# A change to a kernel

A Trainium2 kernel in raw Bass. Each change is traced through the code before it is run; then its result is given, and at the end why.

## The inputs

From the reference program:

~~~python
D_MODEL = 1024
BATCH = 1
SEQ = 2048
DEPTH = 1
DEC_BATCH = 8
DEC_SEQ = 8
PAST_LEN = 4096
PAGE_SIZE = 128
HD = 64
N_ATT_HEADS = D_MODEL // 128
ATT_WIDTH = N_ATT_HEADS * HD
MLSTM_HEADS = 4
MLSTM_WIDTH = D_MODEL - ATT_WIDTH
MLSTM_HD = MLSTM_WIDTH // MLSTM_HEADS
ROT_DIM = HD // 4
ROPE_THETA = 500000.0
DILATED = ((128, 1), (512, 4), (2048, 16))
MAX_WINDOW = 2048
BLOCK = 128
CONV_W = 4
CHUNK = 128
D_FF = 4 * D_MODEL
EPS = 1e-6
IN_SIZES = (ATT_WIDTH, ATT_WIDTH, ATT_WIDTH, 2 * MLSTM_WIDTH, MLSTM_WIDTH, MLSTM_WIDTH, 2 * MLSTM_HEADS)
IN_COLS = sum(IN_SIZES)
IN_SPLITS = tuple(int(s) for s in np.cumsum(IN_SIZES)[:-1])
kernel_name = 'dilated_swa_mlstm_hybrid_step'
_drawn_inputs = setup_inputs
def setup_inputs(seed: int = 0) -> dict:
    key = jax.random.key(seed)
    ks = jax.random.split(key, 20)
    nrm = jax.random.normal
    wb = min(MAX_WINDOW, PAST_LEN)
    f_bias = jnp.linspace(3.0, 6.0, MLSTM_HEADS, dtype=jnp.float32)[None, :] + 0.1 * nrm(ks[9], (DEPTH, MLSTM_HEADS))
    i_bias = 0.1 * nrm(ks[10], (DEPTH, MLSTM_HEADS))
    return {
        'x_prompt': nrm(ks[0], (BATCH, SEQ, D_MODEL), jnp.float32),
        'x_sample': nrm(ks[1], (DEC_BATCH, DEC_SEQ, D_MODEL), jnp.float32),
        'cache_win_k': nrm(ks[2], (DEPTH, DEC_BATCH, wb, N_ATT_HEADS, HD), jnp.float32),
        'cache_win_v': nrm(ks[3], (DEPTH, DEC_BATCH, wb, N_ATT_HEADS, HD), jnp.float32),
        'state_conv': nrm(ks[4], (DEPTH, DEC_BATCH, CONV_W - 1, 2 * MLSTM_WIDTH), jnp.float32),
        'state_C': 0.2 * nrm(ks[5], (DEPTH, DEC_BATCH, MLSTM_HEADS, MLSTM_HD, MLSTM_HD), jnp.float32),
        'state_n': 0.2 * nrm(ks[6], (DEPTH, DEC_BATCH, MLSTM_HEADS, MLSTM_HD), jnp.float32),
        'state_m': jax.random.uniform(ks[7], (DEPTH, DEC_BATCH, MLSTM_HEADS), jnp.float32, 0.0, 4.0),
        'norm1_g': 1.0 + 0.01 * nrm(ks[8], (DEPTH, D_MODEL)),
        'w_in': nrm(ks[11], (DEPTH, D_MODEL, IN_COLS)) * D_MODEL ** -0.5,
        'b_gate': jnp.concatenate([i_bias, f_bias], axis=-1),
        'w_conv': nrm(ks[12], (DEPTH, CONV_W, 2 * MLSTM_WIDTH)) * CONV_W ** -0.5,
        'b_conv': 0.01 * nrm(ks[13], (DEPTH, 2 * MLSTM_WIDTH)),
        'mh_norm_g': 1.0 + 0.01 * nrm(ks[14], (DEPTH, MLSTM_WIDTH)),
        'w_out': nrm(ks[15], (DEPTH, D_MODEL, D_MODEL)) * D_MODEL ** -0.5,
        'norm2_g': 1.0 + 0.01 * nrm(ks[16], (DEPTH, D_MODEL)),
        'w_up': nrm(ks[17], (DEPTH, D_MODEL, D_FF)) * D_MODEL ** -0.5,
        'w_down': nrm(ks[18], (DEPTH, D_FF, D_MODEL)) * D_FF ** -0.5,
        'norm_f_g': 1.0 + 0.01 * nrm(ks[19], (D_MODEL,)),
    }
def setup_inputs(seed=0):
    import zlib
    import numpy as np
    out = dict(_drawn_inputs(seed))
    spreads = {}
    factors = {'norm1_g': 2.942,
     'mh_norm_g': 45.689,
     'norm2_g': 32.355,
     'norm_f_g': 32.677,
     'b_conv': 8.0}
    for name, (base, spread) in spreads.items():
        noise = np.random.default_rng([zlib.crc32(name.encode()), seed]).standard_normal(out[name].shape)
        drawn = base * np.exp(spread * noise) if base else spread * noise
        out[name] = __import__('jax').numpy.asarray(drawn.astype(out[name].dtype))
    for name, factor in factors.items():
        out[name] = (out[name] * factor).astype(out[name].dtype)
    return out
~~~

## The kernel

This version passes the check below. Parts that the changes do not touch are left out, as marked.

~~~python
import numpy as np
import concourse.bass as bass
from concourse import mybir
from contextlib import ExitStack
F32 = mybir.dt.float32
F32R = mybir.dt.float32r
BF16 = mybir.dt.bfloat16
ALU = mybir.AluOpType
ACT = mybir.ActivationFunctionType
AX = mybir.AxisListType
P = 128
D = 1024
KC = D // P
SEQ = 2048
DEC_B, DEC_T = 8, 8
NS = DEC_B * DEC_T
NT = SEQ + NS
TILES = SEQ // P + 1
ROWS = TILES * P
H, HD = 8, 64
AW = H * HD
ROT = HD // 4
MH, MD = 4, 128
MW = MH * MD
# ... lines 25 to 27 left out
NEG = -1.0e30
NCH = SEQ // P
QK, KK, VK, OB, VB = range(5)
CONVW = 4
FRONT = 3 * KC * 512 + 2 * D + 2 * (4 + 8 * P) + 2 * (8 * P + NS)
SHARED_AT = FRONT
REC_AT = SHARED_AT + 2184
# ... lines 35 to 38 left out
class Chain:
    def __init__(self, eng, sem):
        self.eng, self.sem, self.n, self.moved = eng, sem, 0, 0
    def mark(self, ins):
        ins.then_inc(self.sem, 1)
        self.n += 1
# ... lines 45 to 51 left out
class _ChainLoop:
    def __init__(self, chain, trips, per):
        self.chain, self.trips, self.per = chain, trips, per
# ... lines 55 to 66 left out
class Norm:
    def __init__(self, nc, sem, tag, rows_of, xb, xn, small, gain, hi, lo, tr, ident):
        self.nc, self.rows_of, self.xb, self.xn, self.small, self.gain = nc, rows_of, xb, xn, small, gain
        self.hi, self.lo, self.tr, self.ident = hi, lo, tr, ident
        self.x_in = [sem(f"{tag}_x_in{s}") for s in range(2)]
        self.ssq, self.var, self.root, self.xn_ready, self.turned, self.hi_ready, self.lo_ready = (
            sem(f"{tag}_{n}") for n in ("ssq", "var", "root", "xn", "turned", "hi", "lo"))
    def load(self, sp, T, s, first):
        if not first:
            sp.wait_ge(self.xn_ready, T - 1)
        sp.dma_start(self.xb[:, s], self.rows_of(T)).then_inc(self.x_in[s], 16)
# ... lines 78 to 128 left out
    def sync_group(self, sp, n, between=None):
# ... lines 130 to 164 left out
    def pe_group(self, pe, n, after=None):
# ... lines 166 to 177 left out
        ins = nc.tensor.matmul(out, al, bh, start=False, stop=(k == n - 1))
# ... lines 179 to 188 left out
        ins = nc.tensor.matmul(out, a, bl, start=False, stop=(k == n - 1))
# ... lines 190 to 192 left out
def project(K):
    nc, sem = K.nc, K.sem
# ... lines 195 to 199 left out
    with ExitStack() as ctx:
        def sb(name, shape, dt=F32):
            return ctx.enter_context(nc.sbuf_tensor("p1_" + name, shape, dt))
        hT_hi = sb("hT_hi", [P, KC, 9 * P], F32R)
        hT_lo = sb("hT_lo", [P, KC, 9 * P], F32R)
        def front(name, at, shape, dt=F32):
            return K.place("p1_" + name, at, shape, dt)
# ... lines 207 to 217 left out
        small = sb("small", [P, 2, 8])
# ... lines 219 to 250 left out
        norm = Norm(nc, sem, "p1", lambda T: xv[T], xb, xn, small, gain, hT_hi, hT_lo,
# ... lines 252 to 267 left out
        def _(sp):
            def load_first():
                sp.dma_start(first_raw[:].rearrange("p k c -> p (k c)"), K.w_qk[0]).then_inc(wq_in, 16)
            def constants():
                sp.dma_start(gain[:], K.norm1_g.partition_broadcast(P)).then_inc(gain_in, 16)
# ... lines 273 to 277 left out
            def load_tile(x):
                n, src = x // 2, K.win[KK] if x % 2 else K.proj[QK]
                rows = src[P * n:P * (n + 1)]
                if x % 2:
                    rows = rows.rearrange("(e u) c -> u e c", u=16)
                sp.dma_start(staged[:, x], rows).then_inc(staged_in, 16)
# ... lines 284 to 725 left out
class GateTables:
# ... lines 727 to 730 left out
    def __init__(self, K, sb, bank):
        self.K, self.bank = K, bank
        R = self.R
        self.t = {n: sb("gt_" + n, [R, P]) for n in ("ig", "fg", "mag", "soft", "lf", "b", "u", "U", "g", "ng", "mt",
                                                     "w_in", "e_mt", "w_T", "ones")}
        col = sb("gt_col", [R, 8])
        self.MP, self.NGT, self.WTI, self.MN = (col[:, k:k + 1] for k in range(4))
        self.ends = sb("gt_ends", [MH, 2, NCH])
        self.msc = sb("gt_msc", [MH, NCH + 1])
        names = ("own", "pad", "gates_in", "ends_out", "ends_in", "m_out", "m_in", "ng_out",
                 "tabs_out", "fin", "act_step", "wti_in")
        self.s = {n: K.sem("gt_" + n) for n in names}
        self.ends_dram = K.dram("gate_ends", (2, self.RP))
        self.mprev_dram = K.dram("gate_mprev", (self.RP,))
        self.tab_dram = K.dram("gate_tab", (4, self.RS, DEC_T))
        self.wti_dram = K.dram("gate_wti", (R,))
# ... lines 747 to 756 left out
        K, s, t = self.K, self.s, self.t
# ... lines 758 to 763 left out
        K, nc, s, t = self.K, self.K.nc, self.s, self.t
# ... lines 765 to 771 left out
    def sync_m(self, sp):
        K, nc, s = self.K, self.K.nc, self.s
        RP = self.RP
        with nc.allow_non_contiguous_dma(reason="a few words"):
            sp.wait_ge(s["own"], self.M_DONE)
            sp.dma_start(self.mprev_dram.rearrange("(c h) -> h c", h=MH), self.msc[:, 0:NCH]).then_inc(s["m_out"], 16)
            sp.wait_ge(s["m_out"], 16)
            sp.dma_start(self.MP[0:RP, :], self.mprev_dram.rearrange("(r a) -> r a", a=1)).then_inc(s["m_in"], 16)
            sp.dma_start(K.o["m_prompt"].rearrange("a b (h c) -> (a b h) c", c=1), self.msc[:, NCH:NCH + 1]).then_inc(s["fin"], 16)
    def sync_weights(self, sp):
        K, nc, s, t = self.K, self.K.nc, self.s, self.t
        RP = self.RP
        with nc.allow_non_contiguous_dma(reason="a few words"):
# ... lines 785 to 790 left out
            sp.dma_start(K.wti[:], self.wti_dram.partition_broadcast(P)).then_inc(s["wti_in"], 16)
    def sync_sample(self, sp):
        K, nc, s, t = self.K, self.K.nc, self.s, self.t
        RP, R = self.RP, self.R
        with nc.allow_non_contiguous_dma(reason="a few words"):
            sp.dma_start(K.ng_sample, t["ng"][RP:R, 0:DEC_T]).then_inc(s["fin"], 16)
# ... lines 797 to 811 left out
        own = self.own = Chain(act, s["act_step"])
# ... lines 813 to 816 left out
        A, s, t, own = self.K.nc.scalar.activation, self.s, self.t, self.own
# ... lines 818 to 822 left out
        own.mark(A(self.WTI, self.MP, ACT.Exp, bias=self.NGT))
# ... lines 824 to 839 left out
    def dve_gates(self, dve):
# ... lines 841 to 844 left out
        chain.mark(v.tensor_scalar(t["ng"][:], t["g"][:], -1.0, None, ALU.mult))
        chain.link(v.tensor_tensor(t["mt"][:], t["b"][:], t["g"][:], ALU.add))
        chain.link(v.tensor_copy(self.NGT, t["ng"][:, P - 1:P]))
        assert chain.n == self.G_DONE
        chain.link(v.tensor_copy(self.MN, t["mt"][:, P - 1:P]))
        assert chain.n == self.LAST
    def dve_tables(self, dve, taken):
        K, s, RP = self.K, self.s, self.RP
# ... lines 853 to 860 left out
class Slots:
    BANKS = 4
    FIRST = 3
    def __init__(self):
        self.sets = []
        for n in range(NCH):
            for a in range(3):
                blocks = 1 if a == 2 or (n if a == 0 else n % 4) == 0 else 2
                for y in range(blocks):
                    self.sets.append((n, a, y, blocks, y == blocks - 1))
        self.count = len(self.sets)
        span = self.count - self.FIRST
        self.at = {}
        for q in range(4 * NCH):
            self.at.setdefault(self.FIRST + q * span // (4 * NCH), []).append(("S", "x", "in", "c")[q % 4] + str(q // 4))
        self.slot_of = {piece: g for g, pieces in self.at.items() for piece in pieces}
        order = []
        for g in range(self.count + 1):
            for piece in self.at.get(g, ()):
                order += self.groups(piece)
            if g:
                order += self.values(g - 1)
            if g < self.count:
                order += [("pt", g, 0), ("pt", g, 1)]
        self.place = {group: k for k, group in enumerate(order)}
        self.taken, counts = {}, {"a": 0, "d": 0}
        for group in order:
            by = "a" if group[0] == "x" or (group[0] == "pt" and (group[2] == 0 or self.busy(group[1]))) else "d"
            counts[by] += 1
            self.taken[group] = (by, counts[by])
        self.order = order
# ... lines 892 to 920 left out
def mix_prompt(K):
    nc, sem = K.nc, K.sem
    HW = HD + 2
    HV = HD + 1
    VW = MD + 1
    T = Slots()
    with ExitStack() as ctx:
        def sb(name, shape, dt=F32):
            return ctx.enter_context(nc.sbuf_tensor("mx_" + name, shape, dt))
        C = K.C
        staged = K.place("mx_staged", 0, [P, 2 * NCH, AW])
        later = [12 * AW]
        def front(name, *shape):
# ... lines 934 to 943 stand in the diff
        mk = sb("mk", [P, 5, P])
        top = sb("top", [P, 2, H])
        maskT = sb("maskT", [P, P])
        mq = sb("mq", [P, 2, MH, P])
        mkk = sb("mkk", [P, 2, MH, P])
# ... lines 949 to 955 stand in the diff
        hh, sq, hg, gs = front("hh", MH, MD), front("sq", MH, MD), front("hg", MH, MD), front("gs", MW)
        hb = front("hb", 2, MH, MD)
        sm = sb("sm", [P, 10, MH])
        sc = [ctx.enter_context(nc.psum_tensor(f"mx_sc{i}", [P, 2, 512], F32)) for i in range(2)]
        rot = [ctx.enter_context(nc.psum_tensor(f"mx_rot{i}", [P, 512], F32)) for i in range(4)]
        opening = [sc[0][:, 0], sc[0][:, 1], sc[1][:, 0], sc[1][:, 1]] + [r[:] for r in rot]
        s = {n: sem("mx_" + n) for n in (
            "staged_turned", "q_out", "k_out", "mk_in", "fills", "masked",
            "scores", "maxes", "exps", "made", "taken_a", "taken_d", "gain_in",
            "arg", "wm", "recip", "hh", "sq", "ms", "rms", "scale", "hg", "gs", "hb", "own", "pool_own", "next_in")}
        taken = {"a": s["taken_a"], "d": s["taken_d"]}
        v_in = [sem(f"mx_v_in{a}") for a in range(3)]
        q_ready = [sem(f"mx_q_ready{a}") for a in range(3)]
# ... lines 969 to 976 stand in the diff
        def queries(t, a, n):
            if a == 0:
                return t[P * n:P * (n + 1)]
            if a == 1:
                return t[0:SEQ].rearrange("(b p r) c -> r b p c", p=P, r=4)[n // 4, n % 4]
            return t[0:SEQ].rearrange("(p r) c -> r p c", r=16)[n]
        def keys(t, a, n):
            if a == 0:
                return [(slice(0, P), t[P * n:P * (n + 1)].rearrange("(e u) c -> u e c", u=16))]
            if a == 1:
                i, j = n // 4, n % 4
                return [(slice(32 * x, 32 * (x + 1)),
                         t[512 * j + P * x:512 * j + P * (x + 1)].rearrange("(e w r) c -> r w e c", w=4, r=4)[i]) for x in range(4)]
            return [(slice(0, P), t[0:SEQ].rearrange("(p r) c -> r p c", r=16)[n])]
# ... lines 991 to 1007 left out
        def _(sp):
            def load_v(a, n):
                for r, src in keys(K.win[VK], a, n):
                    sp.dma_start(v_raw[a][r], src).then_inc(v_in[a], 16)
            def load_ml(m):
                p, t = m % 2, slice(m * P, (m + 1) * P)
                sp.dma_start(mq[:, p], qkt[0:MH, :, t].rearrange("h p t -> p h t")).then_inc(qkv_in[p], 16)
                sp.dma_start(mkk[:, p], qkt[MH:2 * MH, :, t].rearrange("h p t -> p h t")).then_inc(qkv_in[p], 16)
                sp.dma_start(vx[:, p, :, 0:MD], K.proj[VB, t, :].rearrange("p (h d) -> p h d", h=MH)).then_inc(qkv_in[p], 16)
                sp.dma_start(ob[:, p], K.proj[OB, t, :]).then_inc(qkv_in[p], 16)
            def load_gb(m):
                p = m % 2
                sp.dma_start(gb[:, p], K.ng_rows[MH * m:MH * (m + 1), :].partition_broadcast(P)).then_inc(gb_in[p], 16)
# ... lines 1021 to 1028 left out
            sp.dma_start(mhg[:], K.ins["mh_norm_g"].partition_broadcast(P)).then_inc(s["gain_in"], 16)
            for a in range(3):
                for n in range(LEAD[a]):
                    sp.wait_ge(v_ready[a], n + 1)
                    load_v(a, n + 1)
            for g in range(T.count + 6):
                for m in T.pieces(g - 1, "c"):
                    if m + 2 < NCH:
# ... lines 1037 to 1039 left out
                        load_gb(m + 2)
                if 2 <= g < T.count + 2 and T.sets[g - 2][4]:
                    n, a = T.sets[g - 2][0:2]
                    after(sp, T.taken[T.values(g - 2)[-1]])
                    sp.dma_start(queries(K.parts[a], a, n), part[a][:, n % 2].rearrange("p h c -> p (h c)")).then_inc(part_out[a][n % 2], 16)
# ... lines 1045 to 1050 stand in the diff
                    load_sample_rows(K, sp, s["next_in"])
                for m in T.pieces(g - 5, "in"):
                    sp.wait_ge(s["hb"], m + 1)
# ... lines 1054 to 1064 stand in the diff
            own = Chain(pool, s["pool_own"])
            own.mark(g_.memset(maskT[:], 0.0))
            for a in range(3):
                own.mark(g_.memset(vh[a][:, :, :, HD:HV], 1.0))
            own.wait()
            own.link(g_.affine_select(out=maskT[:], in_=maskT[:], compare_op=ALU.is_ge, fill=NEG, base=0,
                                      pattern=[[1, P]], channel_multiplier=-1))
            def values_in(a, n):
# ... lines 1073 to 1075 left out
                g_.tensor_copy(vh[a][:, n % 2, :, 0:HD], v_raw[a][:].rearrange("p (h d) -> p h d", h=H)).then_inc(v_ready[a], 1)
            def arguments(m):
# ... lines 1078 to 1080 left out
                g_.tensor_tensor(arg[:], gb[:, p], maskT[:].rearrange("p (a t) -> p a t", a=1).broadcast_to([P, MH, P]),
                                 ALU.add).then_inc(s["arg"], 1)
# ... lines 1083 to 1093 left out
            pool.wait_ge(s["q_out"], NCH)
# ... lines 1095 to 1098 left out
            for g in range(T.count + 6):
                for m in T.pieces(g - 1, "in"):
# ... lines 1101 to 1106 left out
                    g_.tensor_tensor(gs[:], ob[:, m % 2], mhg[:], ALU.mult).then_inc(s["gs"], 1)
# ... lines 1108 to 1112 left out
                if 2 <= g < T.count + 2 and T.sets[g - 2][4]:
                    n, a = T.sets[g - 2][0:2]
                    if n + LEAD[a] < NCH:
                        values_in(a, n + LEAD[a])
                if g < T.count and T.sets[g][1] and T.sets[g][2] == 0 and T.sets[g][0] + 1 < NCH:
                    queries_in(T.sets[g][1], T.sets[g][0] + 1)
                for m in T.pieces(g - 2, "S"):
                    if m + 1 < NCH:
                        arguments(m + 1)
                for m in T.pieces(g - 4, "in"):
                    pool.wait_ge(s["hg"], m + 1)
                    pool.wait_ge(s["scale"], m + 1)
                    if m >= 2:
                        pool.wait_ge(hb_out[m % 2], 16 * (m // 2))
                    g_.tensor_tensor(hb[:, m % 2], hg[:], bc(sm[:, 8]), ALU.mult).then_inc(s["hb"], 1)
        @block.scalar
        def _(act):
            A = nc.scalar.activation
            nc.scalar.preload_act_table_set(LN_EXP)
            for n in range(NCH):
# ... lines 1133 to 1144 left out
            def weights(m):
                act.wait_ge(s["arg"], m + 1)
                if m:
                    after(act, T.taken["S", m - 1, 0])
                for h in range(MH):
                    ins = A(wm[:, h], arg[:, h], ACT.Exp, bias=K.tab_p[:, 0, MH * m + h:MH * m + h + 1])
                ins.then_inc(s["wm"], 1)
            act.wait_ge(s["k_out"], NCH)
# ... lines 1153 to 1181 left out
        def _(dve):
            v = nc.vector
            chain = Chain(dve, s["own"])
            v.memset(vx[:, :, :, MD:VW], 1.0).then_inc(s["fills"], 1)
# ... lines 1186 to 1196 left out
            def maxes(g):
                n, a, y, blocks, _ = T.sets[g]
                if y == 0 and n >= 2:
                    dve.wait_ge(part_out[a][n % 2], 16 * (n // 2))
# ... lines 1201 to 1283 left out
        def _(pe):
# ... lines 1285 to 1292 left out
            pe.wait_ge(s["q_out"], NCH)
            pe.wait_ge(s["k_out"], NCH)
# ... lines 1295 to 1320 left out
            def values(g):
# ... lines 1322 to 1324 left out
                pe.wait_ge(v_ready[a], n + 1)
# ... lines 1326 to 1373 left out
class OutHead:
    def __init__(self, K):
        place, sem = K.place, K.sem
        self.K = K
        self.w_hi = place("out_w_hi", 0, [P, KC, D], F32R)
        at = REC_AT
        self.w_raw = place("out_w_raw", at, [P, KC, D])
        self.w_lo = place("out_w_lo", at, [P, KC, D], F32R)
        self.pt = [place("out_pt0", at + 8192, [P, 3, H, HD + 2]), place("out_pt1", SHARED_AT, [P, 3, H, HD + 2])]
        ma0, mb0 = place("out_ma0", at + 9776, [P, AW]), place("out_mb0", at + 10288, [P, AW])
        self.st = place("out_st", at + 10800, [P, 2, 8, 3, H])
        mb1 = place("out_mb1", SHARED_AT + 1584, [P, AW])
        at = 8192
        ma1 = place("out_ma1", at, [P, AW])
        self.ma, self.mb = (ma0, ma1), (mb0, mb1)
        self.xt = [place(f"out_xt{q}", at + 512 + D * q, [P, D]) for q in range(3)]
        self.prod = place("out_prod", at + 3584, [P, 3, H, HD])
        self.mT_hi = place("out_mT_hi", at + 5120, [P, 2, KC, P], F32R)
        self.mT_lo = place("out_mT_lo", at + 7168, [P, 2, KC, P], F32R)
        self.xn = place("out_xn", at + 9216, [P, D])
        self.small = place("out_small", at + 10240, [P, 8])
        self.prod_first = place("out_prod_first", TOP, [P, 3, H, HD])
        self.xg = place("out_xg", TOP + 17408, [P, D])
        self.w_in = [sem(f"out_w_in{q}") for q in range(4)]
        self.w_hi_ready = [sem(f"out_w_hi{q}") for q in range(4)]
        self.w_lo_ready = [sem(f"out_w_lo{q}") for q in range(4)]
        self.tile_in = [sem(f"out_tile_in{q}") for q in range(2)]
        self.shifted, self.exps, self.mixed, self.own = (sem("out_" + n) for n in ("shifted", "exps", "mixed", "own"))
    def load_w(self, sp, q):
        sp.dma_start(self.w_raw[:, 2 * q:2 * q + 2], self.K.ins["w_out"][:, 2 * q:2 * q + 2, :]).then_inc(self.w_in[q], 16)
    def load(self, sp, t):
        K, p, rows = self.K, t % 2, slice(t * P, (t + 1) * P)
        sp.dma_start(self.pt[p][:], K.parts[:, rows, :].rearrange("a p (h c) -> p a h c", h=H)).then_inc(self.tile_in[p], 16)
        sp.dma_start(self.mb[p][:], K.mix[rows, AW:D]).then_inc(self.tile_in[p], 16)
# ... lines 1408 to 1443 left out
class MlpHead:
    def __init__(self, K):
        place, sem = K.place, K.sem
        self.hT_hi = place("mlp_hT_hi", TOP, [P, KC, 6 * P], F32R)
        self.hT_lo = place("mlp_hT_lo", TOP + 6144, [P, KC, 6 * P], F32R)
        self.gain2 = place("mlp_gain2", TOP + 12288, [P, D])
        self.wu_raw = place("mlp_wu_raw", TOP + 13312, [P, KC, 256])
        self.wu_hi0 = place("mlp_wu_hi0", TOP + 15360, [P, KC, 256], F32R)
        self.wu_lo0 = place("mlp_wu_lo0", TOP + 17408, [P, KC, 256], F32R)
        self.wu_in, self.wu_hi_ready, self.wu_lo_ready = sem("mlp_wu_in"), sem("mlp_wu_hi"), sem("mlp_wu_lo")
        self.x2_out = [sem(f"out_x2_out{q}") for q in range(3)]
KT = 13
OLD = 12 * P
KEYS = OLD + NS
QW = 32
def sample_tables():
# ... lines 1460 to 1464 left out
    n = OLD + DEC_T
# ... lines 1466 to 1468 left out
    new[OLD:] = True
# ... lines 1470 to 1472 left out
    count = d16.astype(np.float32) + d4 + d1
    assert (d1.sum(1) == 129).all() and (d4.sum(1) == 129).all() and (d16.sum(1) == 129).all()
    mask = np.where(count > 0, np.log(np.maximum(count, 1.0)), NEG).astype(np.float32)
    mask_new = np.full((DEC_T, DEC_B, DEC_B, DEC_T), NEG, np.float32)
    for b in range(DEC_B):
        mask_new[:, b, b, :] = mask[:, OLD:]
    rows = P // DEC_T
    return np.tile(mask[:, 0:OLD], (rows, 1)), np.tile(mask_new.reshape(DEC_T, DEC_B, NS), (rows, 1, 1))
# ... lines 1481 to 1485 left out
class Turns:
    BANKS = 3
    def __init__(self):
        order = [("q", 0, 0), ("new", 0, 0)]
        for b in range(DEC_B + 1):
            if b < DEC_B:
                order += [("k", b, x) for x in range(12)]
            if b:
                order += [("p", b - 1, i) for i in range(4)]
        self.place = {g: n for n, g in enumerate(order)}
        self.copied, counts = [], {"a": 0, "d": 0}
        for kind, b, i in order:
            by = "a" if i % 2 == 0 and kind != "new" else "d"
            counts[by] += 1
            self.copied.append((by, counts[by]))
# ... lines 1501 to 1511 left out
    sp.dma_start(dst[:, 0:8], cache[b].rearrange("(i r) c -> i r c", r=16)[:, 0:8]).then_inc(landed, 16)
    sp.dma_start(dst[:, 8:12], cache[b, WB - 512:WB, :].rearrange("(i r) c -> i r c", r=4)).then_inc(landed, 16)
def load_sample_rows(K, sp, landed):
    sp.dma_start(K.qs[:], K.proj[QK, SEQ:NT, :]).then_inc(landed, 16)
    sp.dma_start(K.knew[:], K.proj[KK, SEQ:NT, :]).then_inc(landed, 16)
# ... lines 1517 to 1522 stand in the diff
    BH = DEC_B * MH
    S0 = SEQ
    PAIRS = H // 2
    T = Turns()
    with ExitStack() as ctx:
        def sb(name, shape, dt=F32):
            return ctx.enter_context(nc.sbuf_tensor("sm_" + name, shape, dt))
# ... lines 1530 to 1536 stand in the diff
            return K.place("sm_" + name, at, list(shape))
        kin = [K.k_first, sb("kin", [P, 12, AW])]
        later = [12 * AW]
        def front(name, *shape):
            at, later[0] = later[0], later[0] + -(-int(np.prod(shape)) // 8) * 8
            assert later[0] <= FRONT
            return K.place("sm_" + name, at, [P, *shape])
        vin = [front("vin0", 12, AW), sb("vin", [P, 12, AW])]
# ... lines 1545 to 1582 stand in the diff
        def after(eng, out):
            eng.wait_ge(copied[out[0]], out[1])
        @block.sync
        def _(sp):
            def load_k(b):
# ... lines 1588 to 1605 stand in the diff
            for kind, name in ((KK, "k"), (VK, "v")):
                sp.dma_start(K.o[f"win_{name}_sample"][0].rearrange("b s h d -> b s (h d)")[:, WB - DEC_T:WB, :],
                             K.proj[kind, S0:S0 + NS, :].rearrange("(b t) c -> b t c", b=DEC_B)).then_inc(s["rows_out"], 16)
            for b in range(DEC_B - 1):
                if b + 2 < DEC_B:
                    sp.wait_ge(s["turned"], T.turned("k", b, 11))
                    load_k(b + 2)
                if b == 5:
                    sp.wait_ge(s["fin"], 16 * 3)
                    sp.wait_ge(s["C_out"], 16 * MH)
# ... lines 1616 to 1621 left out
                if b == 3:
                    sp.wait_ge(s["hb_ready"], 1)
                    sp.dma_start(K.mix[S0:S0 + NS, AW:D], obs[:]).then_inc(s["fin"], 16)
# ... lines 1625 to 1629 left out
            for t in range(2):
                O.load(sp, t)
            sp.wait_ge(s["o_ready"], DEC_B)
            for h in range(H):
                r, e = QW * (h // 2) + DEC_T * (h % 2), h % 2
                sp.dma_start(K.mix[S0:S0 + NS, HD * h:HD * (h + 1)].rearrange("(b t) d -> t b d", t=DEC_T),
# ... lines 1636 to 1638 left out
        def _(pool):
            g = nc.gpsimd
            own = Chain(pool, s["pool_own"])
            g.memset(qz[:], 0.0).then_inc(s["clear"], 1)
            g.memset(vx[:, :, MD:VW], 1.0).then_inc(s["clear"], 1)
            g.memset(qm[:], 0.0).then_inc(s["clear"], 1)
            by_head = Cs[:].rearrange("p (b h) c -> p b h c", h=MH)
            for h in range(MH):
                pool.dma_start(by_head[:, :, h, 0:MD], K.ins["state_C"][:, h].rearrange("b d e -> d b e")).then_inc(s["C_in"], 16)
# ... lines 1648 to 1654 stand in the diff
                                       mq[:, h].rearrange("p (b t) -> p b t", b=DEC_B)))
            assert own.n == 6
            pool.wait_ge(s["C_new"], 12)
            for h in range(MH):
                pool.dma_start(K.o["C_sample"][0, :, h].rearrange("b d e -> d b e"), by_head[:, :, h, 0:MD]).then_inc(s["C_out"], 16)
# ... lines 1660 to 1664 left out
        def rows(x):
            return P if x < 12 else NS
        @block.scalar
        def _(act):
            A = nc.scalar.activation
            nc.scalar.preload_act_table_set(LN_EXP)
            own = Chain(act, s["act_ml"])
# ... lines 1672 to 1679 left out
            def exps(b):
                p = b % 2
                act.wait_ge(s["maxed"], b + 1)
                A(pr[:, p], pr[:, p], ACT.Exp, bias=st[:, p, 4:5], accum_out=st[:, p, 5:6]).then_inc(s["exps"], 1)
# ... lines 1684 to 1691 left out
            act.wait_ge(s["clear"], 3)
            for e in range(2):
                r = slice(HD * e, HD * (e + 1))
# ... lines 1695 to 1697 left out
            act.wait_ge(s["pe_ml"], 1)
            own.mark(A(Cs[:, :, MD:VW].rearrange("p e a -> p (e a)"), bank[ML[0]][:, 0:BH], ACT.Copy))
            keys(0)
            exps(0)
            act.wait_ge(s["pool_own"], 1)
            for h in range(MH):
                ins = A(arg[:, h], arg[:, h], ACT.Exp, bias=K.tab_s[:, 0, h:h + 1])
            own.mark(ins)
            act.wait_ge(s["pe_ml"], 3)
            for e in range(2):
                ins = A(num[:, 2 * e:2 * e + 2], bank[ML[e]][0:NS, 0:2 * VW].rearrange("p (h c) -> p h c", h=2), ACT.Copy)
            own.mark(ins)
# ... lines 1710 to 1724 left out
        def _(dve):
# ... lines 1726 to 1778 left out
            def kwms(half):
                for h in (2 * half, 2 * half + 1):
                    if half:
                        dve.wait_ge(s["dC"], 6)
# ... lines 1783 to 1785 left out
            def states(half):
                for i, group in enumerate(DC[half]):
                    n = 6 * half + i
                    dve.wait_ge(s["dC"], n + 1)
# ... lines 1790 to 1793 left out
                    ins.then_inc(s["C_new"], 1)
            dve.wait_ge(s["turned"], T.turned("new", 0, 0))
            v.tensor_copy(knT[:], bank[T.bank("new", 0, 0)][:, 0:PAIRS * NS].rearrange("p (c t) -> p c t", c=PAIRS)).then_inc(s["copied_d"], 1)
            dve.wait_ge(s["tab_in"], 32)
            first_half(0)
            dve.wait_ge(s["pe_ml"], 2)
            chain.mark(v.tensor_tensor(kw[:], bank[ML[0]][0:NS, :].rearrange("p (h d) -> p h d", h=MH), bc(K.tab_s[:, 3], MD), ALU.mult))
            dve.wait_ge(s["act_ml"], 2)
# ... lines 1802 to 1805 left out
            dve.wait_ge(s["pe_ml"], 4)
            dve.wait_ge(s["act_ml"], 3)
# ... lines 1808 to 1811 left out
            dve.wait_ge(s["ml_in"], 16 * NML)
# ... lines 1813 to 1829 left out
            dve.wait_ge(s["act_ml"], 5)
# ... lines 1831 to 1835 left out
            dve.wait_ge(s["pool_own"], 2)
            v.tensor_tensor(obs[:], hh.rearrange("p h d -> p (h d)"), obs[:], ALU.mult).then_inc(s["hb_ready"], 1)
# ... lines 1838 to 1850 left out
        def _(pe):
# ... lines 1852 to 1911 left out
            def states(half):
                pe.wait_ge(s["kwm"], 2 * half + 2)
                for i, group in enumerate(DC[half]):
                    n = 6 * half + i
                    if n >= 2:
                        pe.wait_ge(s["C_new"], n - 1)
                    for k, (h, b) in enumerate(group):
                        ins = mm(bank[ML[n % 2]][:, VW * k:VW * (k + 1)], kwm[:, h % 2, b], vx[:, h], start=True, stop=True)
                    ins.then_inc(s["dC"], 1)
# ... lines 1921 to 1924 left out
            tp(bank[ML[0]][:, 0:BH], n32[:], ident[0:BH, 0:BH]).then_inc(s["pe_ml"], 1)
            for h in range(MH):
                mm(bank[ML[1]][0:NS, NS * h:NS * (h + 1)], mkk[:, h], mq[:, h], start=True, stop=True)
            pe.wait_ge(s["act_ml"], 1)
            for h in range(MH):
                ins = tp(bank[ML[0]][0:NS, P * h:P * (h + 1)], mkk[:, h], ident[:])
            ins.then_inc(s["pe_ml"], 1)
# ... lines 1932 to 1934 left out
            pe.wait_ge(s["clear"], 3)
            pe.wait_ge(s["ml_in"], 16 * NML)
# ... lines 1937 to 1939 left out
            ins.then_inc(s["pe_ml"], 1)
            first_half(1)
            second_half(0)
            pe.wait_ge(s["act_ml"], 3)
            pe.wait_ge(s["pool_own"], 6)
            pe.wait_ge(s["C_in"], 16 * MH)
# ... lines 1946 to 1949 left out
            ins.then_inc(s["pe_ml"], 1)
# ... lines 1951 to 1956 left out
            pe.wait_ge(s["C_new"], 12)
            tp(bank[ML[0]][0:BH, 0:MD], Cs[:, :, MD:VW].rearrange("p e a -> p (e a)"), ident[:])
            tp(bank[ML[0]][0:MH, MD:2 * MD], K.C[:, :, MD:VW].rearrange("p h a -> p (h a)"), ident[:]).then_inc(s["n_turned"], 1)
# ... lines 1960 to 1964 left out
def project_out(K):
    nc, sem = K.nc, K.sem
    NP = SEQ // P
    HEAD = 6
    with ExitStack() as ctx:
        O, M = K.out, K.to_mlp
        xt, xn, small, xg = O.xt, O.xn, O.small, O.xg
# ... lines 1972 to 1983 left out
        def _(sp):
# ... lines 1985 to 1988 left out
            sp.dma_start(M.gain2[:], K.ins["norm2_g"].partition_broadcast(P)).then_inc(gain_in, 16)
            for t in range(NP + 1):
# ... lines 1991 to 1993 left out
                if t + 2 == NP:
                    sp.wait_ge(K.mix_out, 16 * H)
                    sp.dma_start(O.ma[0][0:NS], K.mix[SEQ:NT, 0:AW]).then_inc(rows_in, 16)
                    sp.dma_start(O.mb[0][0:NS], K.mix[SEQ:NT, AW:D]).then_inc(rows_in, 16)
# ... lines 1998 to 2018 left out
        def _(act):
# ... lines 2020 to 2042 left out
            for t in range(NP + 2):
                if 0 <= t - 1 < HEAD:
# ... lines 2045 to 2048 left out
                    A(xn[:], xt[n % 3][:], ACT.Square, accum_out=small[:, 0:1]).then_inc(ssq, 1)
# ... lines 2050 to 2053 left out
                if 0 <= t - 1 < HEAD:
                    n = t - 1
                    act.wait_ge(var, n + 1)
                    A(small[:, 2:3], small[:, 1:2], ACT.Ln).then_inc(root, 1)
                    act.wait_ge(root, 2 * n + 1)
                    A(small[:, 3:4], small[:, 2:3], ACT.Exp, scale=-0.5).then_inc(root, 1)
# ... lines 2060 to 2063 left out
                if 0 <= t - 1 < HEAD:
# ... lines 2065 to 2067 left out
                    A(xn[:], xg[:], ACT.Copy, scale=small[:, 7:8]).then_inc(scaled, 1)
# ... lines 2069 to 2072 left out
        def _(dve):
# ... lines 2074 to 2085 left out
            def add(t):
                rows, x = width(t), xt[t % 3]
                dve.wait_ge(x_in[t % 3], 16 * (t // 3) + 16)
                for e in range(2):
                    dve.wait_ge(prod_mm, 2 * t + e + 1)
                    v.tensor_tensor(x[0:rows, 512 * e:512 * e + 512], x[0:rows, 512 * e:512 * e + 512],
                                    bank[4 + 2 * (t % 2) + e][0:rows, :], ALU.add).then_inc(added, 1)
# ... lines 2093 to 2120 left out
            for t in range(NP + 2):
# ... lines 2122 to 2127 left out
                if 0 <= t - 1 < HEAD:
                    dve.wait_ge(ssq, t)
                    v.tensor_scalar(small[:, 1:2], small[:, 0:1], 1.0 / D, EPS, ALU.mult, ALU.add).then_inc(var, 1)
# ... lines 2131 to 2188 left out
def mlp(K):
    nc, sem = K.nc, K.sem
# ... lines 2191 to 2195 left out
    with ExitStack() as ctx:
        def sb(name, shape, dt=F32):
            return ctx.enter_context(nc.sbuf_tensor("mlp_" + name, shape, dt))
# ... lines 2199 to 2202 left out
        small = sb("small", [P, 2, 8])
# ... lines 2204 to 2221 left out
        down_mm, summed, own = sem("mlp_down_mm"), sem("mlp_summed"), sem("mlp_own")
# ... lines 2223 to 2234 left out
        def _(sp):
# ... lines 2236 to 2244 left out
            for g in range(G):
                if g == 0:
# ... lines 2247 to 2249 left out
                    sp.dma_start(gain_f[:], K.ins["norm_f_g"].partition_broadcast(P)).then_inc(gain_f_in, 16)
# ... lines 2251 to 2347 left out
        def _(act):
# ... lines 2349 to 2394 left out
            def squares(T):
# ... lines 2396 to 2399 left out
                A(xn[:, p], xb[:, p], ACT.Square, accum_out=small[:, p, 0:1]).then_inc(ssq, 1)
            def roots(T):
                p = T % 2
                act.wait_ge(var, T + 1)
                A(small[:, p, 2:3], small[:, p, 1:2], ACT.Ln).then_inc(root, 1)
                act.wait_ge(root, 2 * T + 1)
                A(small[:, p, 3:4], small[:, p, 2:3], ACT.Exp, scale=-0.5).then_inc(root, 1)
# ... lines 2407 to 2442 left out
            for g in range(G):
# ... lines 2444 to 2467 left out
                if more:
# ... lines 2469 to 2473 left out
                    for T in range(T0, T0 + n):
                        act.wait_ge(newton, T + 1)
                        act.wait_ge(gained, T + 1)
                        A(xn[:, T % 2], xb[:, T % 2], ACT.Copy, scale=small[:, T % 2, 7:8]).then_inc(scaled, 1)
# ... lines 2478 to 2677 left out
class Kernel:
    pass
def mixers(K):
    with ExitStack() as ctx:
        def sb(name, shape):
            return ctx.enter_context(K.nc.sbuf_tensor("shared_" + name, shape, F32))
        K.k_first = K.place("k_first", 0, [P, 12, AW])
        K.C = sb("C", [P, MH, MD + 1])
        K.qs, K.knew = sb("qs", [NS, AW]), sb("knew", [NS, AW])
# ... lines 2687 to 2692 stand in the diff
        kept = K.sem_count()
        mix_prompt(K)
        K.end_stage(kept)
        mix_sample(K)
        K.end_stage(kept)
INPUTS = [
    ("x", (ROWS, D)), ("norm1_g", (D,)), ("rot", (P, 2, TILES, 2 * ROT)), ("w_gate", (P, KC, 8)), ("b_gate", (8,)),
    ("w_conv", (P, 8, CONVW)), ("b_conv", (P, 8)), ("k_scale", (P, 8)), ("state_conv", (24, 2 * MW)),
    ("w_qk", (8, P, KC * P)), ("w_tok", (5, P, KC, 512)),
    ("cache_k", (DEC_B, WB, AW)), ("cache_v", (DEC_B, WB, AW)),
    ("state_C", (DEC_B, MH, MD, MD)), ("state_n", (DEC_B, MH, MD)), ("state_m", (DEC_B * MH, 1)),
    ("prompt_mask", (P, 5, P)), ("sample_mask", (P, OLD)), ("sample_mask_new", (P, DEC_B, NS)), ("chunk_mask", (NS, NS)), ("token_seq", (NS, DEC_B)),
    ("mh_norm_g", (MW,)), ("w_out", (P, KC, D)), ("norm2_g", (D,)),
    ("w_up", (16, P, KC, 256)), ("w_down", (16, P, 2, D)), ("norm_f_g", (D,)),
]
OUTPUTS = [
    ("y_prompt", (1, SEQ, D)), ("y_sample", (DEC_B, DEC_T, D)),
    ("win_k_prompt", (1, 1, WB, H, HD)), ("win_v_prompt", (1, 1, WB, H, HD)),
    ("conv_prompt", (1, 1, CONVW - 1, 2 * MW)), ("C_prompt", (1, 1, MH, MD, MD)),
    ("n_prompt", (1, 1, MH, MD)), ("m_prompt", (1, 1, MH)),
    ("win_k_sample", (1, DEC_B, WB, H, HD)), ("win_v_sample", (1, DEC_B, WB, H, HD)),
    ("conv_sample", (1, DEC_B, CONVW - 1, 2 * MW)), ("C_sample", (1, DEC_B, MH, MD, MD)),
    ("n_sample", (1, DEC_B, MH, MD)), ("m_sample", (1, DEC_B, MH)),
]
def hybrid_step(nc, ins, outs, debug=None):
    K = Kernel()
    K.nc, K.o = nc, outs
    K.x, K.norm1_g, K.rot, K.w_gate, K.b_gate = (ins[n] for n in ("x", "norm1_g", "rot", "w_gate", "b_gate"))
    K.w_conv, K.b_conv, K.k_scale, K.state_conv = (ins[n] for n in ("w_conv", "b_conv", "k_scale", "state_conv"))
    K.w_qk, K.w_tok, K.ins = ins["w_qk"], ins["w_tok"], ins
    K.new_conv_prompt = outs["conv_prompt"].rearrange("a b w c -> (a b w) c")
    K.new_conv_sample = outs["conv_sample"].rearrange("a b w c -> (a b w) c")
# ... lines 2725 to 2727 left out
    K.proj = dram("proj", (5, ROWS, AW))
    K.win = {KK: outs["win_k_prompt"].rearrange("a z s h d -> (a z s) (h d)"),
             VK: outs["win_v_prompt"].rearrange("a z s h d -> (a z s) (h d)")}
    K.qkt = dram("qkt", (8, P, NT))
    K.dram = dram
    K.parts = dram("parts", (3, SEQ, H * (HD + 2)))
    K.mix = dram("mix", (ROWS, D))
    K.x2 = dram("x2", (ROWS, D))
    K.gate_rows = dram("gate_rows", (2, NCH * MH, P))
    K.gate_sample = dram("gate_sample", (2, DEC_B * MH, DEC_T))
    K.ng_rows = dram("ng_rows", (NCH * MH, P))
    K.ng_sample = dram("ng_sample", (DEC_B * MH, DEC_T))
    with ExitStack() as ctx:
        stage_sems = []
        def sem(name):
            stage_sems.append(nc.alloc_semaphore(name=name))
            return stage_sems[-1]
        K.sem = sem
        K.ident = ctx.enter_context(nc.sbuf_tensor("ident", [P, P], F32))
        K.tab_p = ctx.enter_context(nc.sbuf_tensor("tab_p", [P, 4, NCH * MH], F32))
        K.tab_s = ctx.enter_context(nc.sbuf_tensor("tab_s", [NS, 4, MH], F32))
        K.wti = ctx.enter_context(nc.sbuf_tensor("wti", [P, (NCH + DEC_B) * MH], F32))
        K.ident_ready, K.ident_value = ctx.enter_context(nc.semaphore("ident_ready")), 2
# ... lines 2751 to 2761 left out
        K.end_stage, K.sem_count = end_stage, lambda: len(stage_sems)
        front_at = K.front_at = -(-nc.sbuf_base // 32) * 32
        with nc.sbuf_tensor("front", [P, FRONT], F32):
            K.place = lambda name, at, shape, dt=F32: nc.alloc_sbuf_tensor_at(name, shape, dt, offset=front_at + 4 * at)
# ... lines 2766 to 2774 left out
def lay_out(i):
# ... lines 2776 to 2778 left out
    qk0 = 3 * AW
# ... lines 2780 to 2786 left out
    pos[SEQ:NT] = np.tile(4096 + np.arange(DEC_T), DEC_B)
# ... lines 2788 to 2794 left out
    mask, mask_new = sample_tables()
    chunk_mask, token_seq = sample_chunk_tables()
# ... lines 2797 to 2822 left out
    ins = {n: nc.dram_tensor("in_" + n, s, F32, kind="ExternalInput").ap() for n, s in INPUTS}
# ... lines 2824 to 2827 left out
~~~

## The check

Each version is built for the chip and then run in the instruction-level simulator with its race detector on. The run must end, and the outputs must be finite and agree with the reference within bounds. A version can fail by a data race, a semaphore race, a deadlock, NaN or inf, wrong values, a read of memory that it has not written, or a refusal by the build. The simulator fills memory that was never written with NaN and refuses most reads of bytes that still belong to an earlier tile.

## Change 1, to the kernel above

~~~diff
--- before.py
+++ after.py
@@ -934,10 +934,13 @@
             at, later[0] = later[0], later[0] + -(-int(np.prod(shape)) // 8) * 8
             assert later[0] <= FRONT
             return K.place("mx_" + name, at, [P, *shape])
+        assert -(-nc.sbuf_base // 32) * 32 == K.front_at + 4 * REC_AT
+        sb("mhg_home", [P, MW])
+        mhg = K.small.mhg
+        v_raw = [sb(f"v_raw{a}", [P, AW]) for a in range(3)]
         qT = sb("qT", [P, H // 2, SEQ])
         kT = sb("kT", [P, H // 2, SEQ])
         qg = [None] + [sb(f"qg{a}", [P, 2, H // 2, P]) for a in (1, 2)]
-        v_raw = [sb(f"v_raw{a}", [P, AW]) for a in range(3)]
         vh = [sb(f"vh{a}", [P, 2, H, HV]) for a in range(3)]
         probs, probsT = front("probs", 2, 1024), front("probsT", 2, 1024)
         part = [front(f"part{a}", 2, H, HW) for a in range(3)]
@@ -949,7 +952,6 @@
         vx = sb("vx", [P, 2, MH, VW])
         gb = sb("gb", [P, 2, MH, P])
         ob = sb("ob", [P, 2, MW])
-        mhg = sb("mhg", [P, MW])
         arg = sb("arg", [P, MH, P])
         wm = sb("wm", [P, MH, P])
         scT, kw, num = front("scT", MH, P), front("kw", MH, P), front("num", MH, VW)
@@ -969,8 +971,7 @@
         v_ready = [sem(f"mx_v_ready{a}") for a in range(3)]
         qkv_in = [sem(f"mx_ml_in{p}") for p in range(2)]
         gb_in = [sem(f"mx_gb_in{p}") for p in range(2)]
-        part_out = [[sem(f"mx_part_out{a}{p}") for p in range(2)] for a in range(3)]
-        hb_out = [sem(f"mx_hb_out{p}") for p in range(2)]
+        part_out, hb_out = K.part_out, K.hb_out
         DMAS = (1, 4, 1)
         LEAD = (1, 1, 2)
         qkt = K.qkt
@@ -1045,6 +1046,10 @@
                     if n + LEAD[a] + 1 < NCH:
                         sp.wait_ge(v_ready[a], n + LEAD[a] + 1)
                         load_v(a, n + LEAD[a] + 1)
+                if g == T.count:
+                    for a in range(3):
+                        sp.wait_ge(v_ready[a], NCH)
+                    K.small.load(K, sp)
                 if g == 20:
                     sp.wait_ge(s["staged_turned"], 2 * NCH)
                     load_window(sp, K.k_first, K.ins["cache_k"], 0, s["next_in"])
@@ -1054,11 +1059,6 @@
                     sp.dma_start(K.mix[m * P:(m + 1) * P, AW:D], hb[:, m % 2].rearrange("p h d -> p (h d)")).then_inc(hb_out[m % 2], 16)
             sp.dma_start(K.o["C_prompt"][0, 0].rearrange("h d e -> d h e"), C[:, :, 0:MD]).then_inc(K.state_out, 16)
             sp.wait_ge(s["next_in"], 16 * (2 + SAMPLE_ROWS))
-            for a in range(3):
-                for p in range(2):
-                    sp.wait_ge(part_out[a][p], 16 * (NCH // 2))
-            for p in range(2):
-                sp.wait_ge(hb_out[p], 16 * (NCH // 2))
         @block.gpsimd
         def _(pool):
             g_ = nc.gpsimd
@@ -1517,6 +1517,25 @@
     sp.dma_start(K.mkk[:], K.qkt[MH:2 * MH, :, SEQ:NT].rearrange("h p t -> p h t")).then_inc(landed, 16)
     sp.dma_start(K.mq[:], K.qkt[0:MH, :, SEQ:NT].rearrange("h p t -> p h t")).then_inc(landed, 16)
     sp.dma_start(K.n32[:], K.ins["state_n"].rearrange("b h d -> (b h) d")).then_inc(landed, 16)
+class SmallHomes:
+    def __init__(self, K):
+        place, at = K.place, REC_AT + MW
+        self.arg = place("sm_arg", at, [NS, MH, NS])
+        self.maskS = place("sm_maskS", at + 256, [NS, NS])
+        self.vx = place("sm_vx", at + 320, [NS, MH, MD + 1])
+        self.seq1 = place("sm_seq1", at + 840, [NS, DEC_B])
+        self.obs = place("sm_obs", at + 848, [NS, MW])
+        self.mhg = place("sm_mhg", REC_AT, [P, MW])
+        self.arg_in, self.ml_in = K.sem("sm_arg_in"), K.sem("sm_ml_in")
+    def load(self, K, sp):
+        rows = slice(SEQ, SEQ + NS)
+        for h in range(MH):
+            sp.dma_start(self.arg[:, h].rearrange("p (b t) -> p b t", b=DEC_B),
+                         K.ng_sample.rearrange("(b h) t -> h b t", h=MH)[h].partition_broadcast(NS)).then_inc(self.arg_in, 16)
+        sp.dma_start(self.maskS[:], K.ins["chunk_mask"]).then_inc(self.arg_in, 16)
+        sp.dma_start(self.vx[:, :, 0:MD], K.proj[VB, rows, :].rearrange("p (h d) -> p h d", h=MH)).then_inc(self.ml_in, 16)
+        sp.dma_start(self.seq1[:], K.ins["token_seq"]).then_inc(self.ml_in, 16)
+        sp.dma_start(self.obs[:], K.proj[OB, rows, :]).then_inc(self.ml_in, 16)
 def mix_sample(K):
     nc, sem = K.nc, K.sem
     VW = MD + 1
@@ -1530,7 +1549,7 @@
         O = K.out
         assert -(-nc.sbuf_base // 32) * 32 == K.front_at + 4 * REC_AT
         sb("rec", [P, REC])
-        rec_at = [REC_AT]
+        rec_at = [REC_AT + MW + 1360]
         def rec(name, *shape):
             at, rec_at[0] = rec_at[0], rec_at[0] + -(-int(np.prod(shape[1:])) // 8) * 8
             assert rec_at[0] <= TOP
@@ -1545,38 +1564,36 @@
         vnew = sb("vnew", [NS, AW])
         kT = sb("kT", [P, 2, PAIRS, 512])
         knT = sb("knT", [P, PAIRS, NS])
-        mask, mask_new, pr = front("mask", OLD), front("mask_new", DEC_B, NS), front("pr", 2, KEYS)
+        pr = front("pr", 2, KEYS)
         pT = sb("pT", [P, KT, P])
         qs, knew, mq, mkk, n32 = K.qs, K.knew, K.mq, K.mkk, K.n32
         qz = front("qz", DEC_B, PAIRS, QW)
+        mask, mask_new = front("mask", OLD), front("mask_new", DEC_B, NS)
         osb = sb("osb", [P, DEC_B, 2 * HD])
         st = sb("st", [P, 2, 8])
+        small = K.small
+        vx, arg, obs, mhg, maskS, seq1 = small.vx, small.arg, small.obs, small.mhg[0:NS], small.maskS, small.seq1
         Cs = rec("Cs", P, BH, VW)
         kwm = rec("kwm", NS, 2, DEC_B, MD)
-        vx = rec("vx", NS, MH, VW)
-        arg = rec("arg", NS, MH, NS)
         scT = rec("scT", NS, MH, NS)
         qm = rec("qm", P, MH, 576)
         kw = rec("kw", NS, MH, MD)
         num = rec("num", NS, MH, VW)
-        obs = rec("obs", NS, MW)
-        mhg = rec("mhg", NS, MW)
         hh = knew[:].rearrange("p (h d) -> p h d", h=MH)
         sq = qs[:].rearrange("p (h d) -> p h d", h=MH)
-        maskS = rec("maskS", NS, NS)
-        seq1 = rec("seq1", NS, DEC_B)
         sm = rec("sm", NS, 10, MH)
         bank = [ctx.enter_context(nc.psum_tensor(f"sm_bank{i}", [P, 512], F32)) for i in range(8)]
         SC, PV, ML = (3, 4), 5, (6, 7)
         s = {n: sem("sm_" + n) for n in (
-            "arg_in", "ml_in", "C_in", "C_out", "tab_in", "clear", "pe_ml", "act_ml", "own", "pool_own", "dC", "C_new",
+            "C_in", "C_out", "tab_in", "clear", "pe_ml", "act_ml", "own", "pool_own", "dC", "C_new",
             "hb_ready", "fin", "rows_out", "turned", "copied_a", "copied_d", "scores", "masked", "maxed", "exps", "inverse",
             "summed", "o_ready", "vnew_in", "kwm", "n_turned", "n_rows")}
+        s["arg_in"], s["ml_in"] = small.arg_in, small.ml_in
         k_in = [sem(f"sm_k_in{p}") for p in range(2)]
         v_in = [sem(f"sm_v_in{p}") for p in range(2)]
         copied = {"a": s["copied_a"], "d": s["copied_d"]}
         block = ctx.enter_context(nc.Block(no_gpsimd_drain=True))
-        NML = 4
+        NML = 3
         MEAN_SQUARE = 11
         DC = [[(h, b) for h in half for b in range(DEC_B)] for half in ((0, 1), (2, 3))]
         DC = [[part[i:i + 3] for i in range(0, 16, 3)] for part in DC]
@@ -1588,18 +1605,14 @@
                 load_window(sp, kin[b % 2], K.ins["cache_k"], b, k_in[b % 2])
             def load_v(b):
                 load_window(sp, vin[b % 2], K.ins["cache_v"], b, v_in[b % 2])
-            x = s["ml_in"]
+            load_k(1)
+            for a in range(3):
+                for p in range(2):
+                    sp.wait_ge(K.part_out[a][p], 16 * (NCH // 2))
+            for p in range(2):
+                sp.wait_ge(K.hb_out[p], 16 * (NCH // 2))
             sp.dma_start(mask[:], K.ins["sample_mask"]).then_inc(s["tab_in"], 16)
             sp.dma_start(mask_new[:], K.ins["sample_mask_new"]).then_inc(s["tab_in"], 16)
-            for h in range(MH):
-                sp.dma_start(arg[:, h].rearrange("p (b t) -> p b t", b=DEC_B),
-                             K.ng_sample.rearrange("(b h) t -> h b t", h=MH)[h].partition_broadcast(NS)).then_inc(s["arg_in"], 16)
-            sp.dma_start(maskS[:], K.ins["chunk_mask"]).then_inc(s["arg_in"], 16)
-            sp.dma_start(vx[:, :, 0:MD], K.proj[VB, S0:S0 + NS, :].rearrange("p (h d) -> p h d", h=MH)).then_inc(x, 16)
-            sp.dma_start(seq1[:], K.ins["token_seq"]).then_inc(x, 16)
-            sp.dma_start(obs[:], K.proj[OB, S0:S0 + NS, :]).then_inc(x, 16)
-            sp.dma_start(mhg[:], K.ins["mh_norm_g"].partition_broadcast(NS)).then_inc(x, 16)
-            load_k(1)
             sp.dma_start(vnew[:], K.proj[VK, S0:S0 + NS, :]).then_inc(s["vnew_in"], 16)
             load_v(0)
             load_v(1)
@@ -1648,7 +1661,7 @@
             pool.wait_ge(s["arg_in"], 16 * (MH + 1))
             own.mark(g.tensor_tensor(arg[:], arg[:], maskS[:].rearrange("p (a t) -> p a t", a=1).broadcast_to([NS, MH, NS]), ALU.add))
             pool.wait_ge(s["ml_in"], 16 * NML)
-            own.mark(g.tensor_tensor(obs[:], obs[:], mhg[:], ALU.mult))
+            own.mark(g.tensor_tensor(obs[:], obs[:], mhg, ALU.mult))
             pool.wait_ge(s["clear"], 3)
             for h in range(MH):
                 own.mark(g.tensor_copy(qm[:, h].rearrange("p (b x) -> p b x", x=72)[:, :, 0:DEC_T],
@@ -2687,6 +2700,9 @@
         K.mq, K.mkk = sb("mq", [P, MH, NS]), sb("mkk", [P, MH, NS])
         K.n32 = sb("n32", [DEC_B * MH, MD])
         K.state_out, K.mix_out = K.sem("state_out"), K.sem("mix_out")
+        K.small = SmallHomes(K)
+        K.part_out = [[K.sem(f"mx_part_out{a}{p}") for p in range(2)] for a in range(3)]
+        K.hb_out = [K.sem(f"mx_hb_out{p}") for p in range(2)]
         K.to_mlp = MlpHead(K)
         K.mlp_sems = K.sem_count()
         K.out = OutHead(K)
~~~

### Trace

1. Hunks in order.
- mix_prompt: base assertion, `mhg_home` (512 words), `mhg` becomes `K.small.mhg`, `v_raw` moves ahead of `qT`.
- The old `mhg` allocation goes.
- `part_out`, `hb_out` become K-owned semaphores.
- SP at `g == T.count` waits for `v_ready` and runs `K.small.load`.
- SP's closing waits on the two store semaphore sets go.
- New class SmallHomes: arg, maskS, vx, seq1, obs, mhg, plus `arg_in`, `ml_in`.
- mix_sample: `rec_at` starts 1872 words in; `pr`, `qz`, `mask`, `mask_new` are reordered; five rec buffers and old `mhg` go; NML is 3.
- SP of mix_sample: `load_k(1)` first, then the store waits, then the masks; the nine small loads are gone.
- Pool multiplies by `mhg`, already an AP.
- mixers creates `K.small` and eight semaphores before `kept`.

2. Does the base assertion hold? The shared tensors are C 516 words (padded to 520), qs 512, knew 512, mq 256, mkk 256, n32 128: 2184, exactly `REC_AT - SHARED_AT`. `K.place` takes fixed offsets, and the new lines precede every `sb` call shown. mix_sample asserts the same equation at its own start. It holds.

3. Do the homes match the memory beneath them? `mhg_home` is REC+0..512, where `sm_mhg` sits. v_raw0..2 fill REC+512..2048. The homes start at REC+512: arg 0..256, maskS 256..320, vx 320..836, seq1 840..848, obs 848..1360. Their end is REC+1872, inside v_raw2. None touches `qT` at REC+2048. The prompt total does not grow, since `mhg` only changed position.

4. Can the early load hit v_raw while it is in use? Pool reads v_raw in `tensor_copy(vh..., v_raw[a]...)` with `.then_inc(v_ready[a], 1)`, once per n, so 16 per a. SP waits `v_ready[a] >= NCH` for all three before `K.small.load`. The last `load_v(a, 15)` was issued earlier: a=2 at n=12, a=0 and 1 at n=13. Each landed before the copy which v_ready counts. The loads into arg, vx and obs are ordered after both the last write and the last read.

5. Can that wait deadlock? The final chunk n=15 has 2+2+1 sets. The last n=14 set with a=1 is index count-7, so its `values_in(1, 15)` comes at Pool iteration count-5; a=0 is earlier, and a=2 comes from n=13. What does Pool need from SP up to there? It needs v loads, the gain load, ml and gb loads, and hb stores for chunks two back. At `g == T.count` SP still owes only part stores of sets count-2 and later, hb stores of late pieces and the C_prompt store. Pool's hb wait `16 * (m // 2)` concerns chunk m-2. Pieces are spaced by about a quarter of a chunk's sets, so chunk m-2's store is long issued. DVE's `part_out` wait is likewise two chunks back. No cycle appears.

6. Source data: `K.ng_sample` is written in `sync_sample` during the project stage, and the QK and KK proj sample rows are already read at g==20 by `load_sample_rows`. The closing wait on the gate store is in left-out lines; the same stage's `K.ng_rows` is read from the prompt start. Nothing printed opens a gap.

7. Semaphores over the boundary. arg_in receives four arg loads and one maskS: 80, waited as `16 * (MH + 1)`. ml_in receives vx, seq1, obs: 48, waited as `16 * NML` with 3. Both, and the part/hb sets, are created before `kept = K.sem_count()`, so `K.end_stage(kept)` keeps them, as it keeps `state_out`. Only full totals are waited for, which is what the Trainium skill's DMA page demands ("DMA: Bandwidth & Descriptors"). Ten more names persist past the mixers; the full semaphore count cannot be formed but is a small growth.

8. The removed waits leave stores in flight at the boundary. Their sources in the prompt front (start 6144): probs to 8192, probsT to 10240, part0 to 11296, part1 to 12352, part2 to 13408, scT 13920, kw 14432, num 14952, hh 15464, sq 15976, hg 16488, gs 17000, hb 17000..18024. Which sample buffers cover part (10240..13408) or hb?

9. Sample front, also starting at 6144: vin0 to 12288, pr to 15488 (2*1600), qz to 16512, mask to 18048, mask_new to 18560, under FRONT = 18568.
- vin0 overlaps part0/part1; `load_v(0)` follows the SP waits.
- mask and mask_new overlap hb; both are issued after those waits.
- qz, which Pool memsets at once, covers only sq, hg and 24 words of gs, all compute buffers, short of hb at 17000. In the old order qz would have been at 17536, under hb; the reorder avoids that.
- pr overlaps part1 and part2. DVE reaches `first_half(0)` only after `dve.wait_ge(s["tab_in"], 32)`, and both mask DMAs were issued after the part waits. ACT's `exps` follows `maxed`. Ordered.

10. `load_k(1)` precedes the waits and writes `kin`, an sb buffer above the front, where no store reads. `k_first` at 0..6144 lies below part0. The DRAM readers of parts and mix (`O.load`) are later on the same SP, after waits for 16*8 on every part_out and hb_out. Sixteen stores per a, eight per parity, match. These waits also cannot hang, as all stores were issued.

11. The REC area in mix_sample: start 1872, Cs 4128 to 6000, kwm to 8048, scT to 8304, qm to 10608, kw to 11120, num to 11640, sm to 11680. The old order totals 11680 too, so the `<= TOP` assertion gives the same answer. Pool's first acts, the qm memset and Cs DMAs, land on the v_raw tail and qT, whose users ended in the prompt stage. They miss the small homes, whose loads may still be in flight. The `vx[:, :, MD:VW]` memset writes column 128 per head while the load writes 0..127: disjoint bytes.

12. Does `out_w_raw` at REC+0..8192 trample the homes? obs, mhg, maskS and seq1 are newly under it. At b==5 SP waits `fin >= 48` and `C_out`. The obs store is issued at b==3 with a fin increment; the other fin stores are in left-out lines, and 48 is the count the wait uses for three stores. Pool's mhg read precedes `pool_own` 2, which DVE awaits before `hb_ready`. vx, seq1 and kwm reads precede C_new 12, hence C_out. num, now under part of `out_st`, is consumed before hb_ready as well. Nothing printed loads w_raw before these waits.

13. mhg's contents: SP loads all 128 partitions in the prompt under gain_in; Pool uses it there for `gs`. No later write touches REC+0..512 before Pool's sample multiply. `mhg[0:NS]` and obs both start at partition 0 with [64, 512]. Legal for Pool in SBUF. The two scopes never reuse the tensor names sm_arg or sm_vx, as the rec versions are removed.

14. Weighing: no fault emerges. The riskiest new access is DVE's first write of pr over part stores still in flight; `dve.wait_ge(s["tab_in"], 32)`, behind SP's part_out waits, closes it. Next is obs under w_raw, closed by the fin wait, whose other increments are unseen. The forecast is a pass.

Verdict before the run: it passes the check (chance of passing: 86 in 100).

### Result

The version passed the check. It also gave the right result on a Trainium2 chip.

## Why change 1 passed

A near version read memory that it had not written, or went out of bounds:

~~~text
RuntimeError: Attempt to read data for sbuf tensor sm_mhg_5013 (id: 70) accessed memory that's potentially conflicting with
  - mx_mhg (line 929, 
~~~

From that version to this one:

~~~diff
--- before.py
+++ after.py
@@ -936,5 +936,6 @@
             return K.place("mx_" + name, at, [P, *shape])
         assert -(-nc.sbuf_base // 32) * 32 == K.front_at + 4 * REC_AT
-        mhg = sb("mhg", [P, MW])
+        sb("mhg_home", [P, MW])
+        mhg = K.small.mhg
         v_raw = [sb(f"v_raw{a}", [P, AW]) for a in range(3)]
         qT = sb("qT", [P, H // 2, SEQ])
@@ -1525,5 +1526,5 @@
         self.seq1 = place("sm_seq1", at + 840, [NS, DEC_B])
         self.obs = place("sm_obs", at + 848, [NS, MW])
-        self.mhg = place("sm_mhg", REC_AT, [NS, MW])
+        self.mhg = place("sm_mhg", REC_AT, [P, MW])
         self.arg_in, self.ml_in = K.sem("sm_arg_in"), K.sem("sm_ml_in")
     def load(self, K, sp):
@@ -1572,5 +1573,5 @@
         st = sb("st", [P, 2, 8])
         small = K.small
-        vx, arg, obs, mhg, maskS, seq1 = small.vx, small.arg, small.obs, small.mhg, small.maskS, small.seq1
+        vx, arg, obs, mhg, maskS, seq1 = small.vx, small.arg, small.obs, small.mhg[0:NS], small.maskS, small.seq1
         Cs = rec("Cs", P, BH, VW)
         kwm = rec("kwm", NS, 2, DEC_B, MD)
@@ -1661,5 +1662,5 @@
             own.mark(g.tensor_tensor(arg[:], arg[:], maskS[:].rearrange("p (a t) -> p a t", a=1).broadcast_to([NS, MH, NS]), ALU.add))
             pool.wait_ge(s["ml_in"], 16 * NML)
-            own.mark(g.tensor_tensor(obs[:], obs[:], mhg[:], ALU.mult))
+            own.mark(g.tensor_tensor(obs[:], obs[:], mhg, ALU.mult))
             pool.wait_ge(s["clear"], 3)
             for h in range(MH):
~~~

The place most easily broken is `mhg`, now loaded once in `mix_prompt` and read again in `mix_sample` with no second DMA. The rule comes from the message: most reads through one tensor are refused when those bytes belong to another tensor written there, even at the same address with the right values.

In the near version `mhg = sb("mhg", [P, MW])` received the DMA as `mx_mhg`. The sample stage then read `sm_mhg`, placed at the same `REC_AT`, which nothing had written. The message names that pair. The reading instruction is likely Pool's `g.tensor_tensor(obs[:], obs[:], mhg[:], ALU.mult)`.

Here `mhg = K.small.mhg` makes the load, the prompt's `gs` product and the sample product all use one tensor. `sb("mhg_home", [P, MW])` only reserves the space and is never accessed. The home grew to `[P, MW]` because the prompt uses all partitions, and the sample takes `small.mhg[0:NS]`.

The other homes overlay `v_raw` safely. Each is written under its own name before it is read, and the loads follow `sp.wait_ge(v_ready[a], NCH)`.

In both versions the same `REC_AT` bytes hold the gain, so the near failure looks like the checker's only; that version on a chip is not run.

The trace in hindsight. The forecast was right. Step 13 decided it: one `mhg` tensor, written in the prompt, untouched until the sample product. It argued from bytes and did not state the ownership rule.

- Step 5, "part stores of sets count-2 and later": that store is issued earlier in the same SP iteration, so only set count-1 is owed.
- Step 9, "mask and mask_new overlap hb": hb ends at 18024 and mask_new starts at 18048; only mask overlaps it.
- Step 11, "land on the v_raw tail and qT": qm spans 8304 to 10608, past qT's end at 10240, into kT.

Steps 6 and 12 leaned on left-out lines (the gate store's closing wait, the other fin stores, the seq1 reads). The passing run settles these doubts for the simulator, and the chip gave the right result.

To carry over. When a buffer loaded in one stage is kept for the next by placing a second tensor at its address, check that the load and every later read use the same tensor object, since most reads of bytes written under another name are refused by this checker.
